# A change to a kernel

A Trainium2 kernel in raw Bass. Each change is traced through the code before it is run; then its result is given, and at the end why.

## The inputs

From the reference program:

~~~python
D_MODEL = 1024
BATCH = 1
SEQ = 512
DEPTH = 2
DEC_BATCH = 8
DEC_SEQ = 8
PAST_LEN = 4096
PAGE_SIZE = 128
D_MIX = D_MODEL
D_CONV = D_MIX // 4
CONV_WIDTH = 31
N_GDN_HEADS = 4
GDN_HEAD_DIM = D_MIX // (2 * N_GDN_HEADS)
D_GDN = N_GDN_HEADS * GDN_HEAD_DIM
GDN_CONV = 4
GDN_CHUNK = 64
D_LRU = D_MIX - D_CONV - D_GDN
N_LRU_BLOCKS = 4
LRU_BLOCK = D_LRU // N_LRU_BLOCKS
LRU_CONV = 4
LRU_C = 8.0
D_FF = 2816
N_EXPERTS = 8
TOP_K = 2
D_FF_EXPERT = 1408
MOE_BLOCK = 128
N_DENSE_LAYERS = (DEPTH + 1) // 2
N_MOE_LAYERS = DEPTH // 2
EPS = 1e-6
IN_SIZES = (D_CONV, D_CONV, 3 * D_GDN, D_GDN, N_GDN_HEADS, N_GDN_HEADS, D_LRU, D_LRU)
D_IN = sum(IN_SIZES)
kernel_name = 'hybrid_conv_gdn_rglru_adaln_step'
~~~

The reference program's inputs, by name, type and shape:

~~~text
x_prompt: float32 [1, 512, 1024]
x_sample: float32 [8, 8, 1024]
c_prompt: float32 [1, 1024]
c_sample: float32 [8, 1024]
state_conv_a: float32 [2, 8, 30, 256]
state_conv_qkv: float32 [2, 8, 3, 1536]
state_delta: float32 [2, 8, 4, 128, 128]
state_conv_lru: float32 [2, 8, 3, 256]
state_lru: float32 [2, 8, 256]
w_ada: float32 [2, 1024, 6144]
b_ada: float32 [2, 6144]
norm1: float32 [2, 1024]
norm2: float32 [2, 1024]
w_in: float32 [2, 1024, 3080]
w_out: float32 [2, 1024, 1024]
conv_a_w: float32 [2, 31, 256]
conv_a_b: float32 [2, 256]
ln_a_g: float32 [2, 256]
ln_a_b: float32 [2, 256]
conv_qkv_w: float32 [2, 4, 1536]
gdn_a_log: float32 [2, 4]
gdn_dt_bias: float32 [2, 4]
gdn_norm: float32 [2, 128]
conv_lru_w: float32 [2, 4, 256]
conv_lru_b: float32 [2, 256]
lru_w_a: float32 [2, 4, 64, 64]
lru_b_a: float32 [2, 256]
lru_w_i: float32 [2, 4, 64, 64]
lru_b_i: float32 [2, 256]
lru_lambda: float32 [2, 256]
lru_norm: float32 [2, 256]
ffn_wg: float32 [1, 1024, 2816]
ffn_wu: float32 [1, 1024, 2816]
ffn_wd: float32 [1, 2816, 1024]
router_w: float32 [1, 1024, 8]
router_b: float32 [1, 8]
moe_wg: float32 [1, 8, 1024, 1408]
moe_wu: float32 [1, 8, 1024, 1408]
moe_wd: float32 [1, 8, 1408, 1024]
final_norm: float32 [1024]
~~~

## The kernel

This version passes the check below. Parts that the changes do not touch are left out, as marked.

~~~python
from contextlib import ExitStack
import concourse.bass as bass
from concourse import mybir
F32 = mybir.dt.float32
U32 = mybir.dt.uint32
F32R = mybir.dt.float32r
ALU = mybir.AluOpType
ACT = mybir.ActivationFunctionType
AX_X = mybir.AxisListType.X
P = 128
L = 2
TP = 512
NB = 8
NS = 8
TS = NB * NS
T = TP + TS
HN = T // 2
HP = TP - HN
G9 = NB + 1
D = 1024
KD = D // P
M_ADA = 6 * KD
M_IN = 24
FF = 22
NE = 8
FE = 11
# ... lines 27 to 30 left out
RING = 4
SLOT = FE * P
WK = KD * P
# ... lines 34 to 38 left out
CAP = 256
# ... lines 40 to 49 left out
C_ID, C_TRI, C_BTRI, C_BONE, C_BM, C_IOTA, C_LVL = 0, 128, 256, 320, 384, 392, 400
C_SLOT = C_LVL + LEVELS * P
# ... lines 52 to 54 left out
for _name, _w in (("b_ada", M_ADA), ("norm1", KD), ("norm2", KD), ("conv_a_w", 2 * WA), ("conv_qkv_w", 12 * WQ),
                  ("conv_lru_w", 2 * WQ), ("conv_a_b", 2), ("ln_a_g", 2), ("ln_a_b", 2), ("conv_lru_b", 2),
                  ("lru_b_a", 2), ("lru_b_i", 2), ("lru_lambda", 2), ("lru_norm", 2), ("gdn_norm", 1),
                  ("a_log", H), ("dt_bias", H)):
# ... lines 59 to 69 stand in the diff
        _f += _nf
        _t += _nt
LOG1P = [1.0 / (2 * i + 1) for i in range(9, 0, -1)]
def build(nc, io):
    ctx = ExitStack()
    with ctx:
        sb = lambda name, shape, dt=F32: ctx.enter_context(nc.sbuf_tensor(name, shape, dt))
        sem = lambda name: ctx.enter_context(nc.semaphore(name))
        xT = sb("xT", [P, KD, T])
        hT = sb("hT", [P, KD, T])
        ring_f = sb("ring", [P, RING3 * SLOT])
        RS = sb("RS", [P, T])
        EPSC = sb("EPSC", [P, 2])
        SQ = sb("SQ", [P, 2, T])
        CO = sb("CO", [P, C_END])
# ... lines 85 to 95 stand in the diff
        ST = sb("ST", [P, 2 * NB])
        SN = sb("SN", [P, 2 * G9])
        ABt = sb("ABt", [P, NCH, 2 * H])
        SM = sb("SM", [P, 16, NCH * H])
        LM = sb("LM", [P, L, 8, 2])
# ... lines 101 to 112 left out
        PG = sb("PG", [P, NCH, 2, NPASS + 1])
        GS = sb("GS", [P, 2])
        with ExitStack() as mixers:
            mb_ = lambda name, shape: mixers.enter_context(nc.sbuf_tensor(name, shape, F32))
            PJ = mb_("PJ", [P, M_IN * CW])
            UA = mb_("UA", [P, 2, CA])
            QC = mb_("QC", [P, 12, T])
            XA = mb_("XA", [P, 2, T])
            XL = mb_("XL", [P, 2, T])
            SP_ = mb_("SP_", [P, H, P])
            SS = mb_("SS", [P, NB, H, P])
            SC = mb_("SC", [P, 2, NB, WA - 1])
# ... lines 125 to 130 stand in the diff
            AH, AL = fb_("AH", [P, FE, T]), fb_("AL", [P, FE, T])
            VH, VL = fb_("VH", [P, RING3, SLOT]), fb_("VL", [P, RING3, SLOT])
# ... lines 133 to 136 left out
        SG_ = sb("SG_", [P, NCH, CAP], F32R)
        SGT = sb("SGT", [P, 2, T], F32R)
# ... lines 139 to 144 stand in the diff
        raw3 = lambda s, w: ring_f[:, s * SLOT:s * SLOT + w]
        hf = hT[:].rearrange("p k t -> p (k t)")
        AF = hf[:, 0:2 * T].rearrange("p (b t) -> p b t", b=2)
        BR = hf[:, 2 * T:4 * T].rearrange("p (a t) -> p a t", a=2)
        JUNK = hf[:, 4 * T:5 * T]
# ... lines 150 to 156 left out
        ident, tri = CO[:, C_ID:C_ID + P], CO[:, C_TRI:C_TRI + P]
        btri, bone = CO[0:TS, C_BTRI:C_BTRI + TS], CO[0:TS, C_BONE:C_BONE + TS]
        bm, iota = CO[0:TS, C_BM:C_BM + NB], CO[:, C_IOTA:C_IOTA + NE]
# ... lines 160 to 166 stand in the diff
            l2_sqrt lam_abs lg_exp lg_pe ln_done ln_mean ln_sq ln_sub ln_sum ln_used lru_g_pe lru_new
            lru_scan lru_sqrt lru_t lru_tz mat_pe mk_ready mod_done moe_done new_states nr_ready o_copied
            o_pe on_pe on_scaled on_sq on_sqrt ones_ready out_done out_states p_copied p_pe pads_ready
            pg_ready pool_own q_silu qg_ready r_ready rhs_ready rows_out rs_sqrt s_ready sc_pe silu_z
            sm_mask sm_pe sm_upd small_exp small_exp2 small_ready small_tanh sp_exp sp_zero sq_ready
            sq_used st_done st_own st_pe st_ready states_in t_done t_pe tr_evac tr_pe um_ready vn_copied
            vn_pe w3_used w_used wh_ready wl_ready x_ready y_ready ya_ready yb_ready yc_pe yc_ready yc_sq
            yc_sqrt yh_ready yl_ready""".split()
        S = {n: sem(n) for n in names}
        landed = [sem(f"landed{i}") for i in range(RING)]
# ... lines 177 to 180 left out
        def slot_of(f0, s):
            return (f0 + s) % RING
        def wait_landed(eng, f0, s, j):
            eng.wait_ge(landed[(f0 + s) % RING], (j + ((f0 + s) // RING + 1)) * 16)
        @block.sync
        def _(sp):
# ... lines 187 to 217 stand in the diff
                            g = hv * G3 + i
                            src, w = (io["ffn_gu"][hv * 2 * FE + i], WK) if i < 2 * FE else (io["ffn_dn"][hv, i - 2 * FE], SLOT)
                            fill3(src, w, g, g - 2 if g > 2 else None)
                    for i in range(AHEAD):
                        fill3(io["ffn_gu"][i], WK, 2 * G3 + i, 2 * G3 + i - 2)
                    sp.wait_ge(S["wl_ready"], B_MOE)
                else:
                    sp.wait_ge(S["nr_ready"], 1)
                    rounds = sp.value_load(NR[0:1, 0:1], min_val=1, max_val=ROUNDS)
                    with sp.Fori(0, rounds) as rd:
                        with sp.Fori(0, NE) as e:
                            for i in range(GX):
                                src = io["moe_gu"][e, i] if i < 2 * FE else io["moe_dn"][e, i - 2 * FE]
                                fill3(src, WK, B_MOE + i, rd * (NE * GX) + e * GX + (B_MOE + i - 2))
                    for i in range(AHEAD):
                        sp.wait_ge(S["wl_ready"], rounds * (NE * GX) + (B_MOE + i - 2))
                        sp.dma_start(raw3((B_MOE + i) % RING3, WK), io["moe_gu"][0, i]).then_inc(landed3[(B_MOE + i) % RING3], 16)
            sp.wait_ge(S["y_ready"], KD)
            sp.dma_start(io["y"], hT[:]).then_inc(S["out_done"], 16)
            sp.wait_ge(S["out_done"], 16)
# ... lines 238 to 243 stand in the diff
            for b in range(2):
                pe.wait_ge(free_m[b], t1 // 2)
                pe.wait_ge(free_s[b], t1 // 2)
            for r in range(2):
                for c in range(2):
                    if r == 0:
                        pe.wait_ge(S["conv_a"], 2 * l + c + 1)
                        src = XA[:, c, :]
                    else:
                        pe.wait_ge(S["ln_sq"], 2 * l + c + 1)
                        src = SQ[:, c, :]
                    mm(PB[2 * r][:, 0:HN], ONES[:], src[:, 0:HN], start=(c == 0), stop=(c == 1))
                    end = mm(PB[2 * r + 1][:, 0:HN], ONES[:], src[:, HN:T], start=(c == 0), stop=(c == 1))
# ... lines 257 to 261 left out
            mm(PB[7][:, 84:100], ONES[:], g[:, 0:16], start=True, stop=True)
# ... lines 263 to 275 stand in the diff
                end = mm(PB[6][:, 0:HN], ONES[:], SQ[:, c, HN:T], start=(c == 0), stop=(c == 1))
            end.then_inc(S["yc_pe"], 1)
            for i in range(2 * H):
# ... lines 279 to 284 stand in the diff
                tok, m, levels = chunk(n)
# ... lines 286 to 382 left out
        def ffn_pe(pe, l):
            t0 = TILE["ffn", l]
            with pe.Fori(0, 2) as hv:
                for i in range(G3):
# ... lines 387 to 390 left out
                    gu = i < 2 * FE
# ... lines 392 to 512 left out
        def _(pe):
            mm = pe.matmul
            def norm_sums(q):
                if q == 0:
                    pe.wait_ge(S["ones_ready"], 2)
                for k in range(KD):
                    pe.wait_ge(S["sq_ready"], KD * q + k + 1)
                    mm(PB[5][:, 0:HN], ONES[:], SQ[:, k % 2, 0:HN], start=(k == 0), stop=(k == KD - 1))
                    mm(PB[6][:, 0:HN], ONES[:], SQ[:, k % 2, HN:T], start=(k == 0), stop=(k == KD - 1)).then_inc(S["sq_used"], 1)
            def tile_mms(slot, b, nk, rhs, first=True, last=True, k0=0):
                for k in range(nk):
                    w = ring[:, slot, k * P:(k + 1) * P]
                    a, z = first and k == 0, last and k == nk - 1
                    mm(PM[b][:, 0:HN], w, rhs(k0 + k)[:, 0:HN], start=a, stop=z)
                    end = mm(PS[b][:, 0:HN], w, rhs(k0 + k)[:, HN:T], start=a, stop=z)
                end.then_inc(S["w_used"], 1)
            def wait_free(b, count):
# ... lines 530 to 564 stand in the diff
                    for k in range(KD):
                        end = mm(PB[7][0:m, n * 8:n * 8 + 8], hT[:, k, tok], WAB[:, l, k, :], start=(k == 0), stop=(k == KD - 1))
                end.then_inc(S["ab_pe"], 1)
                mixer_pe(pe, l)
# ... lines 569 to 575 stand in the diff
                if l % 2 == 0:
# ... lines 577 to 580 left out
            norm_sums(2 * L)
        def mixer_act(act, l):
# ... lines 583 to 586 left out
            act.wait_ge(S["ab_gates"], l + 1)
            fn(SM[:, 1, :], SM[:, 0, :], ACT.Exp).then_inc(S["small_exp"], 1)
            fn(SM[:, 11, :].rearrange("p (n h) -> p n h", h=H), ABt[:, :, 0:H], ACT.Tanh, scale=0.5).then_inc(S["small_tanh"], 1)
            fn(SM[:, 12, 0:H], par("a_log", l, 0, H), ACT.Exp).then_inc(S["small_tanh"], 1)
# ... lines 591 to 598 left out
            for c in range(2):
                for a in range(2):
                    act.wait_ge(S["lru_g_pe"], 4 * l + 2 * c + a + 1)
                    bias = LM[:, l, 6 + a, c:c + 1]
# ... lines 603 to 675 left out
        def l2_root(act, l, i):
# ... lines 677 to 682 left out
            bias = EPSC[:, 1:2] if i < H else EPSC[:, 0:1]
            act.activation(RS[:, 0:HN], PM[i % 2][:, 0:HN], ACT.Sqrt, scale=s, bias=bias).then_inc(S["l2_sqrt"], 1)
            act.activation(RS[:, HN:T], PS[i % 2][:, 0:HN], ACT.Sqrt, scale=s, bias=bias).then_inc(S["l2_sqrt"], 1)
        def on_root(act, l, hh):
            act.wait_ge(S["on_pe"], H * l + hh + 1)
            if hh > 0:
# ... lines 689 to 694 stand in the diff
            if last_use is not None:
                act.wait_ge(S["w3_used"], last_use)
            act.activation(high, raw, ACT.Copy).then_inc(S["wh_ready"], 1)
        def ffn_act(act, l):
            fn, t0, q = act.activation, TILE["ffn", l], 2 * l + 1
            act.wait_ge(S["h_small"], q + 1)
            act.wait_ge(S["out_states"], 16 * 7 * (l + 1))
            for k in range(KD):
                act.wait_ge(S["h_main"], KD * q + k + 1)
                fn(HH[:, k, :], hT[:, k, :], ACT.Copy).then_inc(S["hh_ready"], 1)
            act.wait_ge(S["x_ready"], X_DONE[q])
# ... lines 706 to 775 left out
        def _(act):
            fn = act.activation
            def squares(q):
                if q == 0:
                    act.wait_ge(S["consts"], 8 * 16)
                else:
                    if q < 2 * L:
                        act.wait_ge(S["x_ready"], X_DONE[q])
                    else:
                        act.wait_ge(S["moe_done"], 1)
                for k in range(KD):
                    if KD * q + k >= 2:
                        act.wait_ge(S["sq_used"], KD * q + k - 1)
                    fn(SQ[:, k % 2, :], xT[:, k, :], ACT.Square).then_inc(S["sq_ready"], 1)
            def root(q):
# ... lines 791 to 802 stand in the diff
            act.wait_ge(S["lam_abs"], 1)
            fn(LM[:, :, 1, :], LM[:, :, 0, :], ACT.Exp).then_inc(S["sp_exp"], 1)
# ... lines 805 to 829 stand in the diff
                if l % 2 == 0:
                    ffn_act(act, l)
                else:
# ... lines 833 to 839 stand in the diff
                sv = lambda ap: ap.rearrange("p (b c) -> p b c", c=WQ - 1 + NS)[:, :, WQ - 1:]
                dve.scalar_tensor_tensor(UA[:, c, WA - 1:AO], pj[:, A_GATE + c, WQ - 1:SO], 1.0, pj[:, A_VAL + c, WQ - 1:SO], ALU.add, ALU.mult).then_inc(S["glu_ready"], 1)
                us = UA[:, c, AO:CA].rearrange("p (b c) -> p b c", c=WA - 1 + NS)[:, :, WA - 1:]
                dve.scalar_tensor_tensor(us, sv(pj[:, A_GATE + c, SO:CW]), 1.0, sv(pj[:, A_VAL + c, SO:CW]), ALU.add, ALU.mult).then_inc(S["glu_ready"], 1)
            dve.wait_ge(S["glu_ready"], 4 * (l + 1))
            dve.wait_ge(S["pads_ready"], l + 1)
            def conv(dst, src, so, width, w, bias, last_sem):
# ... lines 847 to 868 left out
            for c in range(2):
                dve.wait_ge(free_s[c], t0 // 2 + 3)
                o = PC["conv_lru_w"][0] + c * WQ
                conv(XL[:, c, :], pj[:, LRU_X + c, :], SO, WQ, PA[:, l, o:o + WQ], par("conv_lru_b", l, c), S["conv_l"])
            for i in range(12):
                dve.wait_ge(free_s[i % 2], (t0 + QKV + i) // 2 + 1)
# ... lines 875 to 880 stand in the diff
            sm = lambda i: SM[:, i, :]
            v3 = lambda i: SM[:, i, :].rearrange("p (n h) -> p n h", h=H)
            b3 = lambda ap: ap.unsqueeze(1).broadcast_to([P, NCH, H])
            then(dve.tensor_tensor(v3(10), ABt[:, :, H:2 * H], b3(par("dt_bias", l, 0, H)), ALU.add))
            dve.scalar_tensor_tensor(sm(0), sm(10), -1.0, sm(10), ALU.mult, ALU.min).then_inc(S["ab_gates"], 1)
# ... lines 886 to 891 left out
            dve.tensor_scalar(sm(2), sm(11), 0.5, 0.5, ALU.mult, ALU.add).then_inc(S["small_ready"], 1)
            dve.tensor_tensor(GSEL[:], SM[0:TS, 3, 16:20].unsqueeze(1).broadcast_to([TS, NB, H]),
                              bm.unsqueeze(2).broadcast_to([TS, NB, H]), ALU.mult).then_inc(S["small_ready"], 1)
# ... lines 895 to 900 left out
            for c in range(2):
                ins = dve.tensor_tensor(XA[:, c, :], XA[:, c, :], RS[:], ALU.mult)
# ... lines 903 to 915 left out
            tr, ti, tz, hs, sq = lw(0), lw(1), lw(2), lw(3), lw(4)
# ... lines 917 to 953 left out
            for n in range(NCH):
# ... lines 955 to 957 left out
                col = lambda i, hh, rows=m: SM[0:rows, i, n * H + hh:n * H + hh + 1]
                mask = tri if n < 4 else btri
                for hh in range(H):
                    then(dve.tensor_scalar(w4(7)[0:m, hh, 0:m], mask[0:m, :], col(3, hh), None, ALU.mult))
                    ins = dve.tensor_scalar(w4(8)[0:m, hh, 0:m], ident[0:m, 0:m], col(2, hh), None, ALU.mult)
# ... lines 963 to 991 left out
                src = b4(1, m)
                if n < 4:
                    dve.wait_ge(S["ks_pe"], q + 1)
                else:
                    dve.wait_ge(S["ks_tr"], l + 1)
                    src = b4(5, m)
                for hh in range(H):
                    ins = dve.scalar_tensor_tensor(w4(12)[0:m, hh, :], src[:, hh, :], col(15, hh), w4(1)[0:m, hh, :], ALU.mult, ALU.add)
# ... lines 1000 to 1026 left out
        def ffn_dve(dve, l, residual_at):
            t0, q = TILE["ffn", l], 2 * l + 1
# ... lines 1029 to 1037 left out
                dve.tensor_tensor(AL[:, pair, :], AF[:, pair % 2, :], f32(AH[:, pair, :]), ALU.subtract).then_inc(S["al_ready"], 1)
            for i in range(AHEAD):
                low(0, i)
            with dve.Fori(0, 2) as hv:
                for i in range(G3):
                    low(hv, i + AHEAD)
                    pair, t = i // 2, t0 + i
                    if i < 2 * FE and i % 2 == 1:
# ... lines 1046 to 1052 left out
                        dve.sem_inc(S["af_ready"], 1)
                    elif 2 <= i <= 2 * FE:
                        act_low(hv, pair - 1)
                    if i >= 2 * FE:
# ... lines 1057 to 1063 stand in the diff
        def moe_dve(dve, l, then):
            q = 2 * l + 1
# ... lines 1066 to 1096 left out
            def select(p):
                for n in range(NCH):
                    col = PG[:, n, 0, bass.ds(p, 1)]
                    ins = dve.tensor_scalar(SG_[:, n, :], CO[:, C_SLOT:C_SLOT + CAP], col, None, ALU.is_equal)
# ... lines 1101 to 1107 left out
                dve.tensor_tensor(BL[:, pair, :], AF[:, pair % 2, 0:CAP], f32(BH[:, pair, :]), ALU.subtract).then_inc(S["bl_ready"], 1)
# ... lines 1109 to 1118 left out
            with dve.Fori(0, rounds) as rd:
                with dve.Fori(0, NE) as e:
                    p = dve.snap(rd * NE + e)
                    for i in range(GX):
                        low(p, i + AHEAD)
                        pair = i // 2
                        if i == 2:
                            dve.wait_ge(S["br_landed"], p * 16 + 16)
                            for j in range(2):
                                ins = dve.tensor_scalar(SGT[:, j, :], BR[:, 0, :], CO[:, C_SLOT + CAP + j:C_SLOT + CAP + j + 1], None, ALU.is_equal)
                                ins.then_inc(S["st_own"], 1)
                            dve.wait_ge(S["st_own"], p * 2 + 2)
                        if i in (4, 6):
                            j = i // 2 - 2
                            ins = dve.tensor_tensor_reduce(JUNK, f32(SGT[:, j, :]), BR[:, 1, :], 1.0, 0.0, ALU.mult, ALU.add, GS[:, j:j + 1])
# ... lines 1134 to 1137 left out
                        if i < 2 * FE and i % 2 == 1:
# ... lines 1139 to 1144 left out
                            dve.sem_inc(S["bf_ready"], 1)
                        elif 2 <= i <= 2 * FE:
                            act_low(p, pair - 1)
                    for j in range(2):
                        for c in range(2):
                            dve.wait_ge(S["yh_ready"], p * 4 + (2 * j + c + 1))
                            cols = slice(c * 512, (c + 1) * 512)
                            dve.scalar_tensor_tensor(YL[:, j, cols], PB[4 + 2 * j + c][:, :], GS[:, j:j + 1], f32(YH[:, j, cols]), ALU.mult,
                                                     ALU.subtract).then_inc(S["yl_ready"], 1)
                    gather_low(p + 1)
# ... lines 1155 to 1161 stand in the diff
                        tmp = TMP[:, m % 2, :]
                        dve.tensor_tensor(pv_s(tmp), pv_s(PB[bb][:, HP:HN]), gm[:, 1:G9].unsqueeze(2).broadcast_to([P, NB, NS]), ALU.mult).then_inc(fb[bb], 1)
                        dve.wait_ge(fb[ba], p * USES[ba] + (FIRST[ba] + ua + 1))
                        dve.wait_ge(fb[bb], p * USES[bb] + (FIRST[bb] + ub + 1))
                        dve.tensor_tensor(xm[:, TP:T], xm[:, TP:T], tmp, ALU.add).then_inc(S["x_ready"], 2)
            dve.wait_ge(S["x_ready"], rounds * (2 * KD * NE) + X_DONE[q])
            dve.wait_ge(S["br_landed"], rounds * (16 * NE) + 16)
            dve.sem_inc(S["moe_done"], 1)
        def router_dve(dve, l, then):
# ... lines 1171 to 1189 left out
            dve.tensor_tensor(GG[:, 1], GG[:, 0], GG[:, 1], ALU.add).then_inc(S["mk_ready"], 1)
            dve.wait_ge(S["mk_ready"], 1)
        @block.vector
        def _(dve):
            own = [0]
            def then(ins):
                own[0] += 1
                ins.then_inc(S["dve_own"], 1)
                dve.wait_ge(S["dve_own"], own[0])
            def log1p_steps(dst, y, s, s2, add):
                then(dve.tensor_scalar(s, y, 2.0, None, ALU.add))
# ... lines 1201 to 1204 left out
                for c in LOG1P[1:]:
# ... lines 1206 to 1211 stand in the diff
                if q == 2 * L:
                    for k in range(KD):
                        dve.scalar_tensor_tensor(hT[:, k, :], xT[:, k, :], FN[:, k:k + 1], RS[:], ALU.mult, ALU.mult).then_inc(S["y_ready"], 1)
                    return
                l, w = q // 2, q % 2
# ... lines 1217 to 1229 stand in the diff
                dve.tensor_tensor(pv_s(tmp), pv_s(PS[b][:, HP:HN]), gm[:, 1:G9].unsqueeze(2).broadcast_to([P, NB, NS]), ALU.mult).then_inc(free_s[b], 1)
                return xm, tmp
# ... lines 1232 to 1243 left out
            log1p_steps(LM[:, :, 5, :], LM[:, :, 1, :], LM[:, :, 3, :], LM[:, :, 4, :], LM[:, :, 2, :])
            then(dve.tensor_scalar(LM[:, :, 5, :], LM[:, :, 5, :], 2.0, None, ALU.mult))
            for a, nm in enumerate(("lru_b_a", "lru_b_i")):
# ... lines 1247 to 1272 stand in the diff
                else:
                    router_dve(dve, l, then)
                    moe_dve(dve, l, then)
            norm_apply(2 * L)
        @block.gpsimd
        def _(pool):
            own = [0]
            def then(ins):
# ... lines 1281 to 1292 stand in the diff
                    pool.wait_ge(S["x_ready"], X_DONE[2 * l])
                for dst, nm in ((SC[:], "st_a"), (SCQ[:], "st_q"), (ST[:], "st_l")):
# ... lines 1295 to 1300 stand in the diff
                then(pool.memset(pads, 0.0))
# ... lines 1302 to 1306 left out
                pool.sem_inc(S["pads_ready"], 1)
# ... lines 1308 to 1310 left out
                pool.dma_start(io["n_a"][l], NA[:]).then_inc(S["out_states"], 16)
                pool.dma_start(io["n_ap"][l], UA[:, :, TP:AO]).then_inc(S["out_states"], 16)
                for i in range(14):
                    m = LRU_X + i if i < 2 else QKV + i - 2
                    pool.wait_ge(free_m[m % 2], (TILE["in", l] + m) // 2 + 1)
# ... lines 1316 to 1364 left out
def _tiles(np, w):
    *b, i, o = w.shape
    w = w.reshape(*b, i // P, P, o // P, P)
    n = len(b)
    return np.ascontiguousarray(np.moveaxis(w, (n + 2, n + 1, n), (n, n + 1, n + 2)))
def _layout(np, a):
    x = np.concatenate([a["x_prompt"][0], a["x_sample"].reshape(TS, D)], 0)
    feat = lambda v: np.moveaxis(v.reshape(*v.shape[:-1], -1, P), -1, 0)
    w_in = a["w_in"]
    parts = np.split(w_in, np.cumsum([256, 256, 1536, 512, H, H, 256]).tolist(), axis=-1)
    a_val, a_gate, qkv, z, b, aa, lx, lg = parts
    w24 = np.concatenate([a_val, a_gate, lx, lg, qkv, z], -1)
# ... lines 1377 to 1386 left out
    put("dt_bias", np.broadcast_to(a["gdn_dt_bias"], (P, L, H)))
    gu = lambda g, u: np.stack([_tiles(np, g), _tiles(np, u)], -4)
    q = feat(np.concatenate([a["state_conv_lru"], a["state_conv_qkv"]], -1))
    dn = _tiles(np, a["ffn_wd"][0]).reshape(KD, P, 2, FE * P).transpose(2, 0, 1, 3)
    out = {
        "consts": _constants(np), "params": params,
# ... lines 1393 to 1401 stand in the diff
        "st_a": feat(a["state_conv_a"]).transpose(1, 0, 4, 2, 3), "st_q": q.transpose(1, 0, 4, 2, 3),
        "st_l": feat(a["state_lru"]).transpose(1, 0, 3, 2).reshape(L, P, 2 * NB),
        "st_d": a["state_delta"].transpose(0, 3, 1, 2, 4),
    }
    return {k: np.ascontiguousarray(v) for k, v in out.items()}
_OUT = {"y": (P, KD, T), "n_a": (L, P, 2, NB, WA - 1), "n_ap": (L, P, 2, WA - 1), "n_q": (L, P, 14, G9, WQ - 1),
        "n_l": (L, P, 2 * G9), "n_dp": (L, P, H, P), "n_d": (L, P, NB, H, P)}
def kernel(**inputs):
# ... lines 1410 to 1414 left out
    io = {k: nc.dram_tensor("in_" + k, v.shape, F32, kind="ExternalInput").ap() for k, v in arrays.items()}
    io.update({k: nc.dram_tensor("out_" + k, s, F32, kind="ExternalOutput").ap() for k, s in _OUT.items()})
# ... lines 1417 to 1429 left out
~~~

## The check

Each version is built for the chip and then run in the instruction-level simulator with its race detector on. The run must end, and the outputs must be finite and agree with the reference within bounds. A version can fail by a data race, a semaphore race, a deadlock, NaN or inf, wrong values, a read of memory that it has not written, or a refusal by the build. The simulator fills memory that was never written with NaN and refuses most reads of bytes that still belong to an earlier tile.

## Change 1, to the kernel above

~~~diff
--- before.py
+++ after.py
@@ -59,11 +59,16 @@
     PC[_name] = (_n, _w)
     _n += _w
 PCOLS = _n
-F_ADA, F_IN, F_OUT, F_GU, F_DN = M_ADA, M_IN, KD, 2 * FF, 2 * KD
+ADA_FIRST = 2 * KD
+ADA_IN, ADA_OUT = (2, 1), (0, 1)
+ADA_BATCH = (0, ADA_FIRST, ADA_FIRST + ADA_IN[0] * M_IN, L * M_ADA - ADA_OUT[1] * KD, L * M_ADA)
+PER = {(s, l): 1 + n for s, v in (("in", ADA_IN), ("out", ADA_OUT)) for l, n in enumerate(v)}
+ADA0 = {("in", 0): ADA_BATCH[1], ("in", 1): ADA_BATCH[2], ("out", 1): ADA_BATCH[3]}
 FILL, TILE = {}, {}
 _f = _t = 0
 for _l in range(L):
-    _stages = [("ada", F_ADA, 0), ("in", F_IN, M_IN), ("out", F_OUT, KD)]
+    _stages = [("ada", ADA_FIRST, 0)] if _l == 0 else []
+    _stages += [("in", PER["in", _l] * M_IN, M_IN), ("out", PER["out", _l] * KD, KD)]
     _stages += [("ffn", 0, 2 * G3)] if _l % 2 == 0 else []
     for _s, _nf, _nt in _stages:
         FILL[_s, _l], TILE[_s, _l] = _f, _t
@@ -85,11 +90,10 @@
         ONES = sb("ONES", [P, P])
         PA = sb("PA", [P, L, PCOLS])
         CT = sb("CT", [P, KD, G9])
-        MOD = sb("MOD", [P, M_ADA, G9])
-        AM = sb("AM", [P, 2, KD, G9])
+        MOD = sb("MOD", [P, L, M_ADA, G9])
+        AM = sb("AM", [P, 2 * L, KD, G9])
         TMP = sb("TMP", [P, 2, TS])
         WAB = sb("WAB", [P, L, KD, 2 * H])
-        WL = sb("WL", [P, L, 2, 2, P])
         FN = sb("FN", [P, KD])
         RW = sb("RW", [P, KD, NE])
         RB = sb("RB", [1, NE])
@@ -125,6 +129,8 @@
             SCQ = mb_("SCQ", [P, 14, NB, WQ - 1])
             NA = mb_("NA", [P, 2, NB, WA - 1])
             NQ = mb_("NQ", [P, 14, G9, WQ - 1])
+            MROW = mb_("MROW", [G9, 2, P])
+            WL = mb_("WL", [P, 2, 2, P])
         with ExitStack() as dense:
             fb_ = lambda name, shape: dense.enter_context(nc.sbuf_tensor(name, shape, F32R))
             HH, HL = fb_("HH", [P, KD, T]), fb_("HL", [P, KD, T])
@@ -139,6 +145,7 @@
         UH, UL = sb("UH", [P, RING3, WK], F32R), sb("UL", [P, RING3, WK], F32R)
         scratch = nc.dram_tensor("gate_rows", (2 * (NPASS + 1), T), F32, kind="Internal").ap()
         PB = [ctx.enter_context(nc.psum_tensor(f"PB{i}", [P, 512], F32)) for i in range(8)]
+        ROW = [PB[7 - b][0:G9, 0:P] for b in range(2)]
         PM, PS = [PB[0], PB[2]], [PB[1], PB[3]]
         pj = PJ[:, :].rearrange("p (m c) -> p m c", c=CW)
         ring = ring_f[:, 0:RING * WK].rearrange("p (s c) -> p s c", s=RING)
@@ -160,7 +167,7 @@
         lvl = lambda v, n: CO[0:n, C_LVL + v * P:C_LVL + v * P + n]
         par = lambda name, l, i=0, w=1: PA[:, l, PC[name][0] + i:PC[name][0] + i + w]
         pv_s = lambda ap: ap.rearrange("p (b s) -> p b s", s=NS)
-        names = """ab_gates ab_pe act_own af_ready ah_ready al_ready bf_ready bh_ready bl_ready br_landed c_act
+        names = """row_out mod_pe ab_gates ab_pe act_own af_ready ah_ready al_ready bf_ready bh_ready bl_ready br_landed c_act
             cnt_pe consts conv_a conv_l conv_q dd_exp dd_min dd_ready dve_own eg_ready free_m0 free_m1
             free_s0 free_s1 gat_pe gate_exp gc_pe gelu_ready glu_ready gt_copied gt_pe h_main h_mul h_small
             hh_ready hl_ready ht_pe hth_ready htl_ready in_small ks_copied ks_pe ks_tr l2_done l2_pe l2_sq
@@ -187,31 +194,28 @@
             first = (("consts", CO), ("params", PA), ("cT", CT), ("x", xT), ("wab", WAB), ("fnorm", FN), ("rw", RW), ("rb", RB))
             for name, dst in first:
                 sp.dma_start(dst[:], io[name]).then_inc(S["consts"], 16)
-            def stream(src, width, f0, nf, guard=True):
-                def fill(j, s):
-                    if guard:
-                        sp.wait_ge(S["w_used"], j * RING + (f0 + s - RING + 1))
-                    sp.dma_start(ring[:, slot_of(f0, s), 0:width], src[j * RING + s]).then_inc(landed[slot_of(f0, s)], 16)
-                if nf == RING:
-                    for s in range(RING):
-                        fill(0, s)
-                else:
-                    with sp.Fori(0, nf // RING) as j:
-                        for s in range(RING):
-                            fill(j, s)
+            def stream(src, f0, nf, rnd, guard=True):
+                with sp.Fori(0, nf // rnd) as j:
+                    for s in range(rnd):
+                        if guard:
+                            sp.wait_ge(S["w_used"], j * rnd + (f0 + s - RING + 1))
+                        sp.dma_start(ring[:, slot_of(f0, s), :], src(j, s)).then_inc(landed[slot_of(f0, s)], 16)
             for l in range(L):
                 if l == 0:
-                    stream(io["w_ada"][l, 0:RING], KD * P, 0, RING, guard=False)
-                    stream(io["w_ada"][l, RING:M_ADA], KD * P, RING, F_ADA - RING)
-                else:
-                    stream(io["w_ada"][l], KD * P, FILL["ada", l], F_ADA)
-                stream(io["w_in"][l], KD * P, FILL["in", l], F_IN)
-                stream(io["w_out"][l], KD * P, FILL["out", l], F_OUT)
+                    stream(lambda j, s: io["w_ada"][s], 0, RING, RING, guard=False)
+                    stream(lambda j, s: io["w_ada"][j * RING + (RING + s)], RING, ADA_FIRST - RING, RING)
+                for stage, nt in (("in", M_IN), ("out", KD)):
+                    per = PER[stage, l]
+                    def source(j, s):
+                        if s % per == per - 1:
+                            return io["w_" + stage][l, j * 4 + s // per]
+                        return io["w_ada"][j * (4 * (per - 1)) + (ADA0[stage, l] + s // per * (per - 1) + s % per)]
+                    stream(source, FILL[stage, l], per * nt, 4 * per)
                 def fill3(src, w, s, used):
                     if used is not None:
                         sp.wait_ge(S["wl_ready"], used)
                     sp.dma_start(raw3(s % RING3, w), src).then_inc(landed3[s % RING3], 16)
-                sp.wait_ge(S["w_used"], FILL["out", l] + F_OUT)
+                sp.wait_ge(S["w_used"], FILL["out", l] + PER["out", l] * KD)
                 if l % 2 == 0:
                     for hv in range(2):
                         for i in range(G3):
@@ -238,6 +242,13 @@
         def chunk(n):
             return (slice(n * P, n * P + P), P, LEVELS) if n < 4 else (slice(TP, T), TS, SLEVELS)
         LVL_ALL = [(n, v) for n in range(NCH) for v in range(chunk(n)[2])]
+        def ada_mms(pe, slot, b):
+            for k in range(KD):
+                end = pe.matmul(ROW[b], CT[:, k, :], ring[:, slot, k * P:(k + 1) * P], start=(k == 0), stop=(k == KD - 1))
+            end.then_inc(S["w_used"], 1)
+        def ada_turn(pe, b, done, col):
+            pe.wait_ge(S["row_out"], done)
+            pe.transpose(PB[4][:, col], MROW[:, b, :], ident[0:G9, 0:G9]).then_inc(S["mod_pe"], 1)
         def mixer_pe(pe, l):
             mm = pe.matmul
             t1 = TILE["in", l] + M_IN
@@ -263,13 +274,13 @@
             mm(PB[7][0:TS, 100:104], bone, g[0:TS, 16:20], start=True, stop=True)
             mm(PB[7][:, 104:136], ONES[0:TS, :], GSEL[:].rearrange("p b h -> p (b h)"), start=True, stop=True).then_inc(S["gc_pe"], 1)
             pe.wait_ge(S["conv_l"], 2 * (l + 1))
-            pe.wait_ge(S["in_small"], 16 * 8 * L)
+            pe.wait_ge(S["in_small"], 16 * 8 * (l + 1))
             for c in range(2):
                 for a in range(2):
                     if 2 * c + a > 0:
                         pe.wait_ge(S["lru_t"], 4 * l + 2 * c + a)
-                    mm(PB[5][:, 0:HN], WL[:, l, a, c, :], XL[:, c, 0:HN], start=True, stop=True)
-                    mm(PB[6][:, 0:HN], WL[:, l, a, c, :], XL[:, c, HN:T], start=True, stop=True).then_inc(S["lru_g_pe"], 1)
+                    mm(PB[5][:, 0:HN], WL[:, a, c, :], XL[:, c, 0:HN], start=True, stop=True)
+                    mm(PB[6][:, 0:HN], WL[:, a, c, :], XL[:, c, HN:T], start=True, stop=True).then_inc(S["lru_g_pe"], 1)
             for c in range(2):
                 pe.wait_ge(S["yc_sq"], 2 * l + c + 1)
                 mm(PB[5][:, 0:HN], ONES[:], SQ[:, c, 0:HN], start=(c == 0), stop=(c == 1))
@@ -279,6 +290,7 @@
                 pe.wait_ge(S["l2_sq"], 8 * l + i + 1)
                 mm(PM[i % 2][:, 0:HN], ONES[:], SQ[:, i % 2, 0:HN], start=True, stop=True)
                 mm(PS[i % 2][:, 0:HN], ONES[:], SQ[:, i % 2, HN:T], start=True, stop=True).then_inc(S["l2_pe"], 1)
+            pe.wait_ge(S["mod_done"], l + 2)
             pe.wait_ge(S["l2_done"], 8 * (l + 1))
             pe.wait_ge(S["yc_sqrt"], l + 1)
             for n in range(NCH):
@@ -530,35 +542,39 @@
                 pe.wait_ge(free_m[b], count)
                 pe.wait_ge(free_s[b], count)
             def gemm(l, stage, nf, rhs):
-                f0, t0 = FILL[stage, l], TILE[stage, l]
+                f0, t0, per = FILL[stage, l], TILE[stage, l], PER[stage, l]
+                na = per - 1
                 def rnd(j, peeled):
-                    for s in range(RING):
-                        wait_landed(pe, f0, s, j)
+                    for s in range(4):
+                        for i in range(na):
+                            wait_landed(pe, f0, per * s + i, j * per)
+                            ada_mms(pe, slot_of(f0, per * s + i), (na * s + i) % 2)
+                        wait_landed(pe, f0, per * s + na, j * per)
                         if not (peeled and t0 + s < 2):
                             wait_free(s % 2, j * 2 + (t0 + s) // 2)
-                        tile_mms(slot_of(f0, s), s % 2, KD, rhs)
+                        tile_mms(slot_of(f0, per * s + na), s % 2, KD, rhs)
+                        for i in range(na):
+                            n = na * s + i
+                            ada_turn(pe, n % 2, j * (4 * na) + (ADA0[stage, l] + n + 1), bass.ds(j * (4 * na * G9) + n * G9, G9))
                 if t0 == 0:
                     rnd(0, True)
                 with pe.Fori(1 if t0 == 0 else 0, nf // RING) as j:
                     rnd(j, False)
             h = lambda k: hT[:, k, :]
             for l in range(L):
+                norm_sums(2 * l)
                 if l == 0:
                     pe.wait_ge(S["c_act"], 1)
-                else:
-                    pe.wait_ge(S["mod_done"], l)
-                f0 = FILL["ada", l]
-                with pe.Fori(0, M_ADA // RING) as j:
-                    for s in range(RING):
-                        wait_landed(pe, f0, s, j)
-                        for k in range(KD):
-                            end = mm(PB[4][:, bass.ds((j * RING + s) * G9, G9)], ring[:, slot_of(f0, s), k * P:(k + 1) * P], CT[:, k, :],
-                                     start=(k == 0), stop=(k == KD - 1))
-                        end.then_inc(S["w_used"], 1)
-                norm_sums(2 * l)
+                    pe.wait_ge(S["rs_sqrt"], 2)
+                    for i in range(ADA_FIRST):
+                        wait_landed(pe, 0, i, 0)
+                        ada_mms(pe, i % RING, i % 2)
+                        if i > 0:
+                            ada_turn(pe, (i - 1) % 2, i, slice((i - 1) * G9, i * G9))
+                    ada_turn(pe, i % 2, i + 1, slice(i * G9, (i + 1) * G9))
                 pe.wait_ge(S["h_main"], KD * (2 * l + 1))
                 pe.wait_ge(S["h_small"], 2 * l + 1)
-                gemm(l, "in", F_IN, h)
+                gemm(l, "in", M_IN, h)
                 for n in range(NCH):
                     tok = slice(n * P, min((n + 1) * P, T))
                     m = tok.stop - tok.start
@@ -569,7 +585,7 @@
                 pe.wait_ge(S["ya_ready"], 2 * (l + 1))
                 pe.wait_ge(S["yb_ready"], H * (l + 1))
                 pe.wait_ge(S["yc_ready"], 2 * (l + 1))
-                gemm(l, "out", F_OUT, h)
+                gemm(l, "out", KD, h)
                 norm_sums(2 * l + 1)
                 pe.wait_ge(S["h_main"], KD * (2 * l + 2))
                 pe.wait_ge(S["h_small"], 2 * l + 2)
@@ -689,6 +705,7 @@
                 act.wait_ge(S["on_scaled"], H * l + hh)
             act.activation(RS[:, 0:HN], PM[hh % 2][:, 0:HN], ACT.Sqrt, scale=1.0 / P, bias=EPSC[:, 0:1]).then_inc(S["on_sqrt"], 1)
             act.activation(RS[:, HN:T], PS[hh % 2][:, 0:HN], ACT.Sqrt, scale=1.0 / P, bias=EPSC[:, 0:1]).then_inc(S["on_sqrt"], 1)
+        MOD_BATCH = {0: 1, 1: 2, 2: 2, 3: 3}
         X_DONE = {1: 2 * KD, 2: 6 * KD, 3: 8 * KD}
         def split_high(act, raw, high, s, g, last_use):
             act.wait_ge(landed3[s], g[1])
@@ -791,12 +808,15 @@
                 act.wait_ge(S["sq_used"], KD * (q + 1))
                 fn(RS[:, 0:HN], PB[5][:, 0:HN], ACT.Sqrt, scale=1.0 / D, bias=EPSC[:, 0:1]).then_inc(S["rs_sqrt"], 1)
                 fn(RS[:, HN:T], PB[6][:, 0:HN], ACT.Sqrt, scale=1.0 / D, bias=EPSC[:, 0:1]).then_inc(S["rs_sqrt"], 1)
+            def row_out(b, used):
+                act.wait_ge(S["w_used"], used)
+                fn(MROW[:, b, :], ROW[b], ACT.Copy).then_inc(S["row_out"], 1)
             def modulate(q):
                 l, w = q // 2, q % 2
-                act.wait_ge(S["mod_done"], l + 1)
+                act.wait_ge(S["mod_done"], MOD_BATCH[q])
                 for k in range(KD):
                     act.wait_ge(S["h_mul"], KD * q + k + 1)
-                    fn(hT[:, k, 0:TP], hT[:, k, 0:TP], ACT.Identity, scale=AM[:, w, k, 0:1], bias=MOD[:, 3 * KD * w + k, 0:1]).then_inc(S["h_main"], 1)
+                    fn(hT[:, k, 0:TP], hT[:, k, 0:TP], ACT.Identity, scale=AM[:, q, k, 0:1], bias=MOD[:, l, 3 * KD * w + k, 0:1]).then_inc(S["h_main"], 1)
             act.wait_ge(S["consts"], 8 * 16)
             act.wait_ge(S["ones_ready"], 2)
             fn(CT[:], CT[:], ACT.Silu).then_inc(S["c_act"], 1)
@@ -805,25 +825,36 @@
             for l in range(L):
                 squares(2 * l)
                 root(2 * l)
+                if l == 0:
+                    for i in range(ADA_FIRST):
+                        row_out(i % 2, i + 1)
                 modulate(2 * l)
                 f0 = FILL["in", l]
                 act.wait_ge(S["pads_ready"], l + 1)
+                per = PER["in", l]
+                na = per - 1
                 for s in range(4):
-                    act.wait_ge(S["w_used"], f0 + s + 1)
+                    for i in range(na):
+                        row_out((na * s + i) % 2, f0 + per * s + i + 1)
+                    act.wait_ge(S["w_used"], f0 + per * (s + 1))
                     func = ACT.Copy if s < 2 else ACT.Tanh
                     smp = pj[:, s, SO:CW].rearrange("p (b c) -> p b c", c=WQ - 1 + NS)[:, :, WQ - 1:]
                     fn(pj[:, s, WQ - 1:WQ - 1 + HN], PM[s % 2][:, 0:HN], func, scale=0.5).then_inc(free_m[s % 2], 1)
                     fn(pj[:, s, WQ - 1 + HN:SO], PS[s % 2][:, 0:HP], func, scale=0.5)
                     fn(smp, pv_s(PS[s % 2][:, HP:HN]), func, scale=0.5).then_inc(free_s[s % 2], 1)
-                with act.Fori(1, F_IN // RING) as j:
+                with act.Fori(1, M_IN // RING) as j:
                     for s in range(RING):
-                        act.wait_ge(S["w_used"], j * RING + (f0 + s + 1))
+                        for i in range(na):
+                            row_out((na * s + i) % 2, j * (4 * per) + (f0 + per * s + i + 1))
+                        act.wait_ge(S["w_used"], j * (4 * per) + (f0 + per * (s + 1)))
                         row = PJ[:, bass.ds((j * RING + s) * CW, CW)]
                         fn(row[:, WQ - 1:WQ - 1 + HN], PM[s % 2][:, 0:HN], ACT.Copy).then_inc(free_m[s % 2], 1)
                         fn(row[:, WQ - 1 + HN:SO], PS[s % 2][:, 0:HP], ACT.Copy)
                         smp = row[:, SO:CW].rearrange("p (b c) -> p b c", c=WQ - 1 + NS)[:, :, WQ - 1:]
                         fn(smp, pv_s(PS[s % 2][:, HP:HN]), ACT.Copy).then_inc(free_s[s % 2], 1)
                 mixer_act(act, l)
+                for i in range(ADA_OUT[l] * KD):
+                    row_out(i % 2, FILL["out", l] + 2 * i + 1)
                 squares(2 * l + 1)
                 root(2 * l + 1)
                 modulate(2 * l + 1)
@@ -833,7 +864,7 @@
                     moe_act(act, l)
             squares(2 * L)
             root(2 * L)
-        def mixer_dve(dve, l, then, log1p_steps):
+        def mixer_dve(dve, l, then, log1p_steps, modulation):
             t0 = TILE["in", l]
             for c in range(2):
                 dve.wait_ge(free_s[c], t0 // 2 + 2)
@@ -875,6 +906,7 @@
                 o = PC["conv_qkv_w"][0] + i * WQ
                 conv(QC[:, i, :], pj[:, QKV + i, :], SO, WQ, PA[:, l, o:o + WQ], None, S["conv_q"])
             dve.wait_ge(S["conv_q"], 12 * (l + 1))
+            modulation(l + 1)
             dve.wait_ge(S["ab_pe"], l + 1)
             then(dve.tensor_copy(ABt[:, 0:4, :], PB[7][:, 0:32].rearrange("p (n c) -> p n c", c=8)))
             then(dve.tensor_copy(ABt[0:TS, 4, :], PB[7][0:TS, 32:40]))
@@ -1057,7 +1089,7 @@
                         m = i - 2 * FE
                         dve.wait_ge(S["w3_used"], hv * G3 + (i + 1))
                         dve.wait_ge(S["x_ready"], hv * (2 * KD) + X_DONE[q])
-                        xm, tmp = residual_at(i % 2, m, 5 * KD)
+                        xm, tmp = residual_at(l, i % 2, m, 5 * KD)
                         dve.wait_ge(free_m[i % 2], hv * (G3 // 2) + (t // 2 + 1))
                         dve.wait_ge(free_s[i % 2], hv * (G3 // 2) + (t // 2 + 1))
                         dve.tensor_tensor(xm[:, TP:T], xm[:, TP:T], tmp, ALU.add).then_inc(S["x_ready"], 2)
@@ -1155,7 +1187,7 @@
                     for m in range(KD):
                         dve.wait_ge(S["sc_pe"], p * KD + (m + 1))
                         dve.wait_ge(S["x_ready"], p * (2 * KD) + X_DONE[q])
-                        xm, gm = xT[:, m, :], MOD[:, 5 * KD + m, :]
+                        xm, gm = xT[:, m, :], MOD[:, l, 5 * KD + m, :]
                         (ba, ua), (bb, ub) = USE["sa", m], USE["sb", m]
                         dve.scalar_tensor_tensor(xm[:, 0:HN], PB[ba][:, 0:HN], gm[:, 0:1], xm[:, 0:HN], ALU.mult, ALU.add).then_inc(fb[ba], 1)
                         dve.scalar_tensor_tensor(xm[:, HN:TP], PB[bb][:, 0:HP], gm[:, 0:1], xm[:, HN:TP], ALU.mult, ALU.add)
@@ -1206,6 +1238,20 @@
                     then(dve.scalar_tensor_tensor(dst, dst, c, s2, ALU.add, ALU.mult))
                 then(dve.scalar_tensor_tensor(dst, dst, 1.0, s, ALU.add, ALU.mult))
                 then(dve.scalar_tensor_tensor(dst, dst, 2.0, add, ALU.mult, ALU.add))
+            def modulation(b):
+                dve.wait_ge(S["mod_pe"], ADA_BATCH[b + 1])
+                for l in range(L):
+                    lo, hi = max(ADA_BATCH[b], l * M_ADA), min(ADA_BATCH[b + 1], (l + 1) * M_ADA)
+                    if lo < hi:
+                        w = hi - lo
+                        tiles = PB[4][:, (lo - ADA_BATCH[b]) * G9:(hi - ADA_BATCH[b]) * G9].rearrange("p (m g) -> p m g", g=G9)
+                        lo -= l * M_ADA
+                        then(dve.tensor_tensor(MOD[:, l, lo:lo + w], tiles, par("b_ada", l, lo, w).unsqueeze(2).broadcast_to([P, w, G9]), ALU.add))
+                for q in [q for q in range(2 * L) if MOD_BATCH[q] == b + 1]:
+                    l, w = q // 2, q % 2
+                    then(dve.scalar_tensor_tensor(AM[:, q], MOD[:, l, KD * (3 * w + 1):KD * (3 * w + 2), :], 1.0,
+                                                  par(f"norm{w + 1}", l, 0, KD).unsqueeze(2).broadcast_to([P, KD, G9]), ALU.add, ALU.mult))
+                dve.sem_inc(S["mod_done"], 1)
             def norm_apply(q):
                 dve.wait_ge(S["rs_sqrt"], 2 * (q + 1))
                 then(dve.reciprocal(RS[:], RS[:]))
@@ -1217,13 +1263,15 @@
                 for k in range(KD):
                     dve.tensor_tensor(hT[:, k, :], xT[:, k, :], RS[:], ALU.mult).then_inc(S["h_mul"], 1)
                 dve.wait_ge(S["h_mul"], KD * (q + 1))
+                if q == 0:
+                    modulation(0)
                 hs = hT[:, :, TP:T].rearrange("p k (b s) -> p k b s", s=NS)
                 bc = lambda ap: ap.unsqueeze(3).broadcast_to([P, KD, NB, NS])
-                then(dve.tensor_tensor(hs, hs, bc(AM[:, w, :, 1:G9]), ALU.mult))
-                dve.tensor_tensor(hs, hs, bc(MOD[:, 3 * KD * w:3 * KD * w + KD, 1:G9]), ALU.add).then_inc(S["h_small"], 1)
-            def residual_at(b, m, g0):
+                then(dve.tensor_tensor(hs, hs, bc(AM[:, q, :, 1:G9]), ALU.mult))
+                dve.tensor_tensor(hs, hs, bc(MOD[:, l, 3 * KD * w:3 * KD * w + KD, 1:G9]), ALU.add).then_inc(S["h_small"], 1)
+            def residual_at(l, b, m, g0):
                 xm = xT[:, m, :] if isinstance(m, int) else xT[:, bass.ds(m, 1), :].rearrange("p a t -> p (a t)")
-                gm = MOD[:, bass.ds(m + g0, 1), :].rearrange("p a t -> p (a t)")
+                gm = MOD[:, l, bass.ds(m + g0, 1), :].rearrange("p a t -> p (a t)")
                 dve.scalar_tensor_tensor(xm[:, 0:HN], PM[b][:, 0:HN], gm[:, 0:1], xm[:, 0:HN], ALU.mult, ALU.add).then_inc(free_m[b], 1)
                 dve.scalar_tensor_tensor(xm[:, HN:TP], PS[b][:, 0:HP], gm[:, 0:1], xm[:, HN:TP], ALU.mult, ALU.add)
                 tmp = TMP[:, b, :]
@@ -1247,26 +1295,19 @@
                 o = PC[nm][0]
                 then(dve.tensor_scalar(LM[:, :, 6 + a, :], PA[:, :, o:o + 2], 0.5, None, ALU.mult))
             for l in range(L):
-                dve.wait_ge(S["w_used"], FILL["ada", l] + F_ADA)
-                then(dve.tensor_tensor(MOD[:], PB[4][:, 0:M_ADA * G9].rearrange("p (m g) -> p m g", g=G9),
-                                       par("b_ada", l, 0, M_ADA).unsqueeze(2).broadcast_to([P, M_ADA, G9]), ALU.add))
-                for w in range(2):
-                    ins = dve.scalar_tensor_tensor(AM[:, w], MOD[:, KD * (3 * w + 1):KD * (3 * w + 2), :], 1.0,
-                                                   par(f"norm{w + 1}", l, 0, KD).unsqueeze(2).broadcast_to([P, KD, G9]), ALU.add, ALU.mult)
-                ins.then_inc(S["mod_done"], 1)
-                dve.wait_ge(S["mod_done"], l + 1)
                 norm_apply(2 * l)
-                mixer_dve(dve, l, then, log1p_steps)
-                f0 = FILL["out", l]
-                base = X_DONE.get(2 * l, 0)
+                mixer_dve(dve, l, then, log1p_steps, modulation)
+                f0, per = FILL["out", l], PER["out", l]
                 with dve.Fori(0, 2) as j:
                     for s in range(4):
                         m = j * 4 + s
-                        dve.wait_ge(S["w_used"], j * 4 + (f0 + s + 1))
-                        xm, tmp = residual_at(s % 2, m, 2 * KD)
+                        dve.wait_ge(S["w_used"], j * (4 * per) + (f0 + per * (s + 1)))
+                        xm, tmp = residual_at(l, s % 2, m, 2 * KD)
                         dve.wait_ge(free_m[s % 2], j * 2 + (TILE["out", l] + s) // 2 + 1)
                         dve.wait_ge(free_s[s % 2], j * 2 + (TILE["out", l] + s) // 2 + 1)
                         dve.tensor_tensor(xm[:, TP:T], xm[:, TP:T], tmp, ALU.add).then_inc(S["x_ready"], 2)
+                if ADA_OUT[l]:
+                    modulation(l + 2)
                 norm_apply(2 * l + 1)
                 if l % 2 == 0:
                     ffn_dve(dve, l, residual_at)
@@ -1281,12 +1322,6 @@
                 own[0] += 1
                 ins.then_inc(S["pool_own"], 1)
                 pool.wait_ge(S["pool_own"], own[0])
-            then(pool.memset(WL[:], 0.0))
-            for l in range(L):
-                for a, nm in enumerate(("lru_w_a", "lru_w_i")):
-                    for b in range(4):
-                        o = 64 * (b % 2)
-                        pool.dma_start(WL[o:o + 64, l, a, b // 2, o:o + 64], io[nm][l, b]).then_inc(S["in_small"], 16)
             for l in range(L):
                 if l > 0:
                     pool.wait_ge(S["out_states"], 16 * 7 * l)
@@ -1295,6 +1330,11 @@
                     pool.dma_start(dst, io[nm][l]).then_inc(S["states_in"], 16)
                 for h2 in range(2):
                     pool.dma_start(SS[:, 4 * h2:4 * h2 + 4], io["st_d"][l, :, 4 * h2:4 * h2 + 4]).then_inc(S["states_in"], 16)
+                then(pool.memset(WL[:], 0.0))
+                for a, nm in enumerate(("lru_w_a", "lru_w_i")):
+                    for b in range(4):
+                        o = 64 * (b % 2)
+                        pool.dma_start(WL[o:o + 64, a, b // 2, o:o + 64], io[nm][l, b]).then_inc(S["in_small"], 16)
                 pool.wait_ge(S["states_in"], 16 * 5 * (l + 1))
                 pads = pj[:, :, SO:CW].rearrange("p m (b c) -> p m b c", c=WQ - 1 + NS)[:, :, :, 0:WQ - 1]
                 then(pool.memset(pj[:, :, 0:WQ - 1], 0.0))
@@ -1393,9 +1433,9 @@
         "cT": feat(np.concatenate([a["c_prompt"], a["c_sample"]], 0)).transpose(0, 2, 1),
         "x": feat(x).transpose(0, 2, 1), "wab": wab, "fnorm": feat(a["final_norm"]),
         "rw": a["router_w"][0].reshape(KD, P, NE).transpose(1, 0, 2), "rb": a["router_b"],
-        "w_ada": _tiles(np, a["w_ada"]).reshape(L, M_ADA, P, KD * P), "w_in": _tiles(np, w24).reshape(L, M_IN, P, KD * P),
+        "w_ada": _tiles(np, a["w_ada"]).reshape(L * M_ADA, P, KD * P), "w_in": _tiles(np, w24).reshape(L, M_IN, P, KD * P),
         "w_out": _tiles(np, a["w_out"]).reshape(L, KD, P, KD * P),
-        "ffn_gu": gu(a["ffn_wg"][0], a["ffn_wu"][0]).reshape(F_GU, P, KD * P), "ffn_dn": dn,
+        "ffn_gu": gu(a["ffn_wg"][0], a["ffn_wu"][0]).reshape(2 * FF, P, KD * P), "ffn_dn": dn,
         "moe_gu": gu(a["moe_wg"][0], a["moe_wu"][0]).reshape(NE, 2 * FE, P, KD * P),
         "moe_dn": a["moe_wd"][0].reshape(NE, FE, P, D),
         "lru_w_a": a["lru_w_a"], "lru_w_i": a["lru_w_i"],
~~~

### Trace

1. Hunks in order.
- Constants: `ADA_BATCH` = (0, 16, 64, 88, 96); `PER` in = 3, 2 and out = 1, 2; `ADA0` = 16, 64, 88. `FILL`: in0 16, out0 88, in1 96, out1 144, end 160. `TILE`: in0 0, out0 24, and in1 even.
- `MOD` and `AM` gain a layer axis; `WL` moves into the mixers scope; `MROW` [9,2,128] is new there.
- `ROW[0]` = `PB[7]`, `ROW[1]` = `PB[6]`; new semaphores `row_out`, `mod_pe`.
- SP `stream` interleaves ada tiles with the in and out tiles.
- PE: `ada_mms`, `ada_turn` (into `PB[4]`), the `in_small` count, a `mod_done` wait, a new `gemm`; the `mod_done >= l` wait is removed.
- ACT: `row_out`, `MOD_BATCH`, new `w_used` counts.
- DVE: `modulation(b)`, indices by `l` and `q`.
- Pool: `WL` memset and load per layer.
- Host: `w_ada` is flattened.

2. Ring counts. For in0, `rnd` = 12 over 6 trips. `wait_landed` needs (j*3 + (16+s)//4 + 1)*16. Fill 16+12j+s is fill number 3j + (16+s)//4 + 1 of its slot, which matches. For in1 and out1, 8 fills per trip give 2 per slot, equal to `j * per`. The guard `j * rnd + (f0 + s - RING + 1)` means fill f-4 is used; each fill raises `w_used` once, in `ada_mms` or `tile_mms`. Source indices: in0 covers 16+8j+0..7, ending at 63; in1 covers 64+4j+0..3, ending at 87; out1 ends at 95. The final wait is 96−8+8 at l=0 and 144+16 at l=1.

3. First batch, PE against ACT. `ada_mms` i=0 writes `PB[7]`, i=1 writes `PB[6]`. Is `PB[6]` still read by `root(0)`? `pe.wait_ge(S["rs_sqrt"], 2)` precedes the loop. At i=2, `PB[7]` is rewritten after `ada_turn(0)` waited `row_out >= 1`; at i=15, `PB[6]` after `row_out >= 14`, row 13. Row 2 overwrites `MROW[:,0]`, which transpose 0 read. ACT waits `w_used >= 3`, raised by a matmul issued after transpose 0. The Trainium skill, "PSUM — Partial Sum Buffer", states that MATMULs start and complete in program order, and a transpose is a MATMUL in transpose mode. That orders the pair on the chip.

4. in0 gemm. Slot s: ada n=2s into `PB[7]`, n=2s+1 into `PB[6]`, tile, then turns waiting 8j+16+n+1. ACT has raised 16 after the first batch, then two per s before the tile copy. PE's turn at s needs ACT's rows at s, which need `w_used` f0+3s+1 and +2, both issued earlier by PE, so there is no cycle. The last trip writes column 5*72+7*9 = 423 to 432, under 512. `PB[4]` batch 0 is read by `modulation(0)`, ahead of `h_small`, which PE waits on before the gemm. `PB[7]` is taken by the `ab_pe` matmuls only after the last turn waited `row_out >= 64`.

5. `MOD` readers and writers. Batch 0 gives layer 0 columns 0..15, and q=0 reads 0..15. Batch 1 (16..63) gives layer 0 columns 16..47 and layer 1 columns 0..15, serving q=1 and q=2 and the residual at `2 * KD` and `5 * KD`. Batch 2 (64..87) gives layer 1 columns 16..39: the gate and q=3. Batch 3 gives columns 40..47 for `moe_dve`, later on DVE behind `then`. `modulate` waits `MOD_BATCH[q]` = 1, 2, 2, 3, which agrees. Mixer use of `PB[4]` follows `mod_done >= l + 2`; the lines using it are left out. The in1 turns write `PB[4]` after `h_small >= 3`, far behind `modulation(1)`.

6. out1 gemm, na=1. `ada_mms` n=s alternates `PB[7]`, `PB[6]`; ACT row i waits 144+2i+1 and uses i%2; turns wait 4j+88+n+1; columns reach 36+27+9 = 72. ACT reaches these rows after `mixer_act`; PE waits `ya/yb/yc_ready` first. Which mixer steps last touch `PB[7]`, `PB[6]` and `PB[4]` is left out. `norm_sums(3)` rewrites `PB[6]` after the turn that waited `row_out >= 96`. Can router matmuls write `PB[4]` before `modulation(3)` reads it? It sits ahead of `norm_apply(3)`, and PE waits `h_small >= 4`.

7. Removed `mod_done >= l` on PE. It guarded `PB[4]` against the earlier DVE read; steps 4 to 6 give the new guards. The in1 ada writes to `PB[7]` and `PB[6]` follow `h_main`, hence `root(2)`.

8. `mod_done` signalling. `dve.sem_inc` is a sequencer increment, but every instruction before it went through `then`, which waits for completion. DVE alone raises it, 1 to 4 in order.

9. `WL` per layer. At l=1 the pool waits `out_states` and `x_ready >= X_DONE[2]` before the memset, so layer 0 LRU matmuls and the ffn's aliased buffers are finished. DMAs follow `then(memset)`. PE waits 16*8*(l+1): layer 1 DMAs cannot be issued before layer 0's wait has passed, given the `x_ready` chain. At l=1 the wait is 256, the full count.

10. The mixers scope shares bytes with the dense scope (`HH`, `HL`, ...) and with later buffers; `MROW` and `WL` themselves share bytes with `UL`. Layer 0: last `MROW` use is in the in0 gemm; `HH` writes follow `h_small` and `out_states`. Layer 1: `MROW` writes follow `squares(2)`, behind `x_ready >= X_DONE[2]`. The out1 rows end before `moe_act` on ACT, and the last transposes end before `mod_pe >= 96`, then `h_small`. `MROW[:, b]` is written under its name by ACT before each transpose.

11. Operand legality. `matmul(ROW[b], CT[:, k, :], ...)`: stationary 128×9, moving 128×128, output 9 partitions from 0. Transpose: input [9,128] with `ident[0:9, 0:9]`, output [128,9] fp32 into PSUM at a register offset; the old code wrote `PB[4]` through `bass.ds` with a matmul. For a transpose with such an offset, the Trainium skill does not say. Each transpose writes disjoint columns and accumulates nothing further, so cleared bits leave the data intact. ACT reads `PB[7]` while PE writes `PB[6]` or `PB[4]`, which are different banks.

12. Space. Persistent: `MOD` +1728 B, `AM` +576 B, `WL` −4096 B. Mixers scope: +1024 +2048 B. Net at most +1280 B if that scope is the largest; the total cannot be formed.

13. Weighing. Counts, indices and batch coverage agree, and no wait cycle appears. The riskiest new access is ACT's overwrite of `MROW[:, b, :]` after the transpose that read it, closed by `act.wait_ge(S["w_used"], used)` on a later matmul; next is the reuse of `PB[7]` at the start of out1, behind the `ya/yb/yc_ready` waits. Remaining risk is a race in left-out mixer lines or a build refusal. The forecast is a pass.

Verdict before the run: it passes the check (chance of passing: 66 in 100).

### Result

The version passed the check.

## Why change 1 passed

A near version failed with a data race:

~~~text
PsumBankConflict: PSUM bank conflict (core 0): Activation READ(PB7) and the earlier PE WRITE(PB7) both use PSUM bank 7, partitions 0-31, and nothing orders them: the earlier instruction is PE instruction #32 and engine Activation is only synchronized with PE instructions through #24.
Prior Instruction I-966 :  PE Matmult out=[dt.float32@PB7_set+384:[[512, 9], [1, 128]]] in=[dt.float32@ring_set+1920:[[4224, 128], [1, 128]], dt.float32@CT_set+63:[[72, 128], [1, 9]]] start_tensor_calc=False stop_tensor_calc=True tile_size=(128, 32) tile_position=(0, 0)  update:S[w_used]++1
[cut]
~~~

From that version to this one:

~~~diff
--- before.py
+++ after.py
@@ -146,5 +146,5 @@
         scratch = nc.dram_tensor("gate_rows", (2 * (NPASS + 1), T), F32, kind="Internal").ap()
         PB = [ctx.enter_context(nc.psum_tensor(f"PB{i}", [P, 512], F32)) for i in range(8)]
-        ROW = [PB[7][0:G9, (2 + b) * P:(3 + b) * P] for b in range(2)]
+        ROW = [PB[7 - b][0:G9, 0:P] for b in range(2)]
         PM, PS = [PB[0], PB[2]], [PB[1], PB[3]]
         pj = PJ[:, :].rearrange("p (m c) -> p m c", c=CW)
@@ -566,4 +566,5 @@
                 if l == 0:
                     pe.wait_ge(S["c_act"], 1)
+                    pe.wait_ge(S["rs_sqrt"], 2)
                     for i in range(ADA_FIRST):
                         wait_landed(pe, 0, i, 0)
~~~

The rule is the message's own, and the Trainium skill, "PSUM — Partial Sum Buffer", agrees: two engines must not touch one bank and quadrant unordered, even at disjoint columns.

The exposed place is the `ROW` pair. `row_out(i % 2, i + 1)` lets ACT read row 0 at `w_used >= 1`, while PE goes straight into `ada_mms` for i=1. The first `row_out` wait, in `ada_turn`, comes after those matmuls.

The near version kept both rows in `PB[7]`. I-966 writes `PB7_set+384`, which is `(2 + 1) * P`, and reads `ring_set+1920` (slot 1, k=7: 1024+896) and `CT_set+63` (7*9): the last matmul of i=1. `norm_sums(0)` issues 16 matmuls and i=0 adds 8, which matches #24; i=1 ends at #32. The ACT read is likely the copy of row 0.

`ROW = [PB[7 - b][0:G9, 0:P] ...]` puts i=1 in `PB[6]`. Each bank is rewritten only after an `ada_turn` has waited for that bank's `row_out`: i=2 follows `row_out >= 1`. `PB[6]` is also read by `root(0)`, and `pe.wait_ge(S["rs_sqrt"], 2)` orders that read before i=1. The split without that wait is not run, and neither is the chip.

The trace in hindsight. Steps 3 and 11 decided it: step 3 checked the `rs_sqrt` wait and the `row_out >= 1` guard on `PB[7]`; step 11 noted that ACT reads `PB[7]` while PE writes "different banks". Step 13 ranked the `MROW` overwrite as riskiest and left out the bank split, which the near run shows to be the fragile point. Steps 5, 6 and 10 rested on left-out mixer and scope lines, and step 12 had no total. The pass settles these for the build and the simulator, along with step 11's doubt on a transpose at a register offset; none of it is settled for the chip.

To carry over. When a change double-buffers a PSUM result between TensorE and a reading engine, check that the two buffers lie in different banks or quadrants, since disjoint columns do not separate them. For a borrowed bank, find the wait that follows its previous reader.
